# A change to a kernel

A Trainium2 kernel in raw Bass. Each change is traced through the code before it is run; then its result is given, and at the end why.

## The inputs

From the reference program:

~~~python
D_MODEL = 1024
BATCH = 1
SEQ = 256
DEPTH = 2
CHUNK = 64
N_MIXERS = 2
RMS_EPS = 1e-6
SWA_WINDOW = 128
SWA_CHUNKS = SWA_WINDOW // CHUNK
A_HEADS = 16
A_KV_HEADS = 4
A_GROUP = A_HEADS // A_KV_HEADS
A_HEAD_DIM = 64
A_Q_DIM = A_HEADS * A_HEAD_DIM
A_KV_DIM = A_KV_HEADS * A_HEAD_DIM
A_QKV_DIM = A_Q_DIM + 2 * A_KV_DIM
B_QK_HEADS = 8
B_V_HEADS = 16
B_HEAD_DIM = 128
B_QK_DIM = B_QK_HEADS * B_HEAD_DIM
B_V_DIM = B_V_HEADS * B_HEAD_DIM
B_CONV_DIM = 2 * B_QK_DIM + B_V_DIM
B_IN_DIM = B_CONV_DIM + B_V_DIM + 2 * B_V_HEADS
CONV_WIDTH = 4
D_FF_DENSE = 2816
N_EXPERTS = 8
TOP_K = 2
D_FF_EXPERT = 3584
kernel_name = 'hybrid_swa_sink_gdn_moe_trunk'
_drawn_inputs = setup_inputs
def setup_inputs(seed: int = 0) -> dict:
    key = jax.random.key(seed)
    ks = jax.random.split(key, 24)
    n_a = (DEPTH + 1) // 2
    n_b = DEPTH // 2
    f32 = jnp.float32
    def w(k, shape, fan_in):
        return jax.random.normal(k, shape, f32) * (fan_in ** -0.5)
    dt = jnp.exp(jax.random.uniform(ks[9], (n_b, B_V_HEADS), f32, np.log(1e-3), np.log(1e-1)))
    return {
        'x': jax.random.normal(ks[0], (BATCH, SEQ, D_MODEL), f32),
        'norm_g': 1.0 + 0.02 * jax.random.normal(ks[1], (DEPTH, 2, D_MODEL), f32),
        'final_norm_g': 1.0 + 0.02 * jax.random.normal(ks[2], (D_MODEL,), f32),
        'attn_w_qkv': w(ks[3], (n_a, D_MODEL, A_QKV_DIM), D_MODEL),
        'attn_b_qkv': 0.02 * jax.random.normal(ks[4], (n_a, A_QKV_DIM), f32),
        'attn_sinks': 0.5 * jax.random.normal(ks[5], (n_a, A_HEADS), f32),
        'attn_w_o': w(ks[6], (n_a, A_Q_DIM, D_MODEL), A_Q_DIM),
        'dn_w_in': w(ks[7], (n_b, D_MODEL, B_IN_DIM), D_MODEL),
        'dn_conv_w': w(ks[8], (n_b, CONV_WIDTH, B_CONV_DIM), CONV_WIDTH),
        'dn_a_log': jnp.log(jax.random.uniform(ks[10], (n_b, B_V_HEADS), f32, 1.0, 16.0)),
        'dn_dt_bias': dt + jnp.log(-jnp.expm1(-dt)),
        'dn_norm_g': 1.0 + 0.02 * jax.random.normal(ks[11], (n_b, B_HEAD_DIM), f32),
        'dn_w_o': w(ks[12], (n_b, B_V_DIM, D_MODEL), B_V_DIM),
        'ffn_w_gate': w(ks[13], (n_a, D_MODEL, D_FF_DENSE), D_MODEL),
        'ffn_w_up': w(ks[14], (n_a, D_MODEL, D_FF_DENSE), D_MODEL),
        'ffn_w_down': w(ks[15], (n_a, D_FF_DENSE, D_MODEL), D_FF_DENSE),
        'moe_w_router': w(ks[16], (n_b, D_MODEL, N_EXPERTS), D_MODEL),
        'moe_w_gate': w(ks[17], (n_b, N_EXPERTS, D_MODEL, D_FF_EXPERT), D_MODEL),
        'moe_w_up': w(ks[18], (n_b, N_EXPERTS, D_MODEL, D_FF_EXPERT), D_MODEL),
        'moe_w_down': w(ks[19], (n_b, N_EXPERTS, D_FF_EXPERT, D_MODEL), D_FF_EXPERT),
    }
def setup_inputs(seed=0):
    import zlib
    import numpy as np
    out = dict(_drawn_inputs(seed))
    spreads = {}
    factors = {}
    for name, (base, spread) in spreads.items():
        noise = np.random.default_rng([zlib.crc32(name.encode()), seed]).standard_normal(out[name].shape)
        drawn = base * np.exp(spread * noise) if base else spread * noise
        out[name] = jnp.asarray(drawn.astype(out[name].dtype))
    for name, factor in factors.items():
        out[name] = (out[name] * factor).astype(out[name].dtype)
    return out
~~~

## The kernel

This version passes the check below. Parts that the changes do not touch are left out, as marked.

~~~python
from contextlib import ExitStack
import numpy as np
import concourse.bass as bass
from concourse import mybir
ALU = mybir.AluOpType
ACT = mybir.ActivationFunctionType
F32 = mybir.dt.float32
F32R = mybir.dt.float32r
I32 = mybir.dt.int32
U32 = mybir.dt.uint32
AX_X = mybir.AxisListType.X
P = 128
SEQ = 256
TB = SEQ // P
# ... lines 15 to 25 left out
VH = 16
# ... lines 27 to 41 left out
def table():
    i, j = np.arange(P)[:, None], np.arange(P)[None, :]
    parts = {
        "ident": i == j,
# ... lines 46 to 55 left out
    for name, a in parts.items():
        TABLE[name] = at
        at += P
        out.append(a.astype(np.float32))
    return np.ascontiguousarray(np.concatenate(out, axis=1))
def alibi():
    slope = np.exp2(-8.0 * np.arange(1, HEADS + 1, dtype=np.float32) / HEADS)
    dist = np.abs(np.arange(CHUNK)[:, None] + CHUNK - np.arange(2 * CHUNK)[None, :]).astype(np.float32)
    a = -(slope.reshape(PAIRS, 2, 1, 1) * dist).transpose(1, 2, 0, 3).reshape(P, PAIRS, 2 * CHUNK)
    first = a.copy()
    first[:, :, :CHUNK] = -BIG
    return np.ascontiguousarray(np.stack([first, a]).astype(np.float32).reshape(2, P, PAIRS * P))
def trunk(nc, x, norm_g, final_norm_g, w_qkv, b_qkv, sinks, w_o, w_in, conv_w, a_log, dt_bias, dn_norm_g,
          dn_w_o, f_gate, f_up, f_down, w_router, e_gate, e_up, e_down, tab, ali, out):
    sems = {}
    psum = nc.alloc_psum_tensor("banks", [P, 8 * 512], F32)
    bank = [psum[:, n * 512:(n + 1) * 512] for n in range(8)]
    products = psum[:, 0:TILES * 512].rearrange("p (t c) -> p t c", t=TILES)
    first_products = psum[:, 5 * 512:(5 + TILES) * 512].rearrange("p (t c) -> p t c", t=TILES)
    base = (nc.sbuf_base + 63) // 64 * 64
    KB = 1024
    def at(name, n, kb, dt=F32, parts=P):
        return nc.alloc_sbuf_tensor_at(name, [parts, n], dt, offset=base + int(kb * KB))
    raw = at("raw", RAW * PANEL, 0)
    whi = at("whi", SPLIT * PANEL, 48, F32R)
    wlo = at("wlo", SPLIT * PANEL, 72, F32R)
    ring = [at(f"ring{n}", PANEL, kb) for n, kb in enumerate((96, 104, 24, 32, 40, 0, 8, 16, 48, 72, 56, 80, 64, 88))]
    xhi = at("xhi", 2048, 96, F32R)
    xlo = at("xlo", 2048, 104, F32R)
    X = at("X", TB * D, 112)[:, :].rearrange("p (b d) -> p b d", b=TB)
    tabs = at("tabs", 10 * P, 120)
    par = at("par", 964, 128)
    S = at("S", GH * BH, 131.875)[:, :].rearrange("p (h d) -> p h d", h=GH)
    W0 = 133.875
    squares = at("squares", TB * D, W0 + 4)[:, :].rearrange("p (b d) -> p b d", b=TB)
    qkv = at("qkv", TB * QKV, W0 + 12)[:, :].rearrange("p (b d) -> p b d", b=TB)
    qT = at("qT", HEADS * SEQ, W0 + 24)[0:HD, :].rearrange("p (n h q) -> p n h q", n=NCH, h=HEADS)
    kT = at("kT", KV_HEADS * (CHUNK + SEQ), W0 + 40)[0:HD, :].rearrange("p (h t) -> p h t", h=KV_HEADS)
    abias = at("abias", 2 * PAIRS * P, W0 + 45)[:, :].rearrange("p (n f) -> p n f", n=2)
    bqkv = at("bqkv", QKV, W0 + 53)
    sc = [at(f"sc{n}", PAIRS * P, W0 + kb) for n, kb in enumerate((59, 63, 4, 8))]
    att = at("att", 5 * NCH * 8, W0 + 0)
    pT = at("pT", PAIRS * P, W0 + 67)[:, :].rearrange("p (j c) -> p j c", j=PAIRS)
    vsh = at("vsh", 2 * 256, W0 + 71)[:, :].rearrange("p (n f) -> p n f", n=2)
    hhi = at("hhi", 512, W0 + 16, F32R)
    hlo = at("hlo", 512, W0 + 18, F32R)
    sil = at("sil", 512, W0 + 30)
# ... lines 103 to 109 stand in the diff
    prj_v = at("prj_v", TB * 512, W0 + 4)[:, :].rearrange("p (b d) -> p b d", b=TB)
    attnT, wT = eight("attnT", 28), eight("wT", 32)
    cvall = at("cvall", 8 * SEQ, W0 + 36)[:, :].rearrange("p (n f) -> p n f", n=8)
    qdecT, ktail = eight("qdecT", 36), eight("ktail", 40)
    qk = eight("qk", 44)
    vb = eight("vb", 48)
    qkT = eight("qkT", 52)
    A = eight("A", 56)
    EB, T = eight("EB", 60), eight("T", 60)
    E, TT = eight("E", 64), eight("TT", 64)
    gm = eight("gm", 68)
    Ac = [at(f"Ac{n}", 8 * 64, W0 + kb)[:, :].rearrange("p (n f) -> p n f", n=8) for n, kb in enumerate((52, 54))]
    Ec = at("Ec", 8 * 64, W0 + 10)[:, :].rearrange("p (n f) -> p n f", n=8)
    Tc = at("Tc", GH * P, W0 + 8)[:, :].rearrange("p (h f) -> p h f", h=GH)
    Pc = at("Pc", GH * 64, W0 + 68)[:, :].rearrange("p (h f) -> p h f", h=GH)
    vnew = at("vnew", GH * BH, W0 + 0)[:, :].rearrange("p (h d) -> p h d", h=GH)
    osq = at("osq", 512, W0 + 8)
    otmp = [at(f"otmp{b}", 512, W0 + kb) for b, kb in enumerate((10, 2))]
    h2hi = at("h2hi", TB * D, W0 + 0, F32R)[:, :].rearrange("p (b d) -> p b d", b=TB)
    h2lo = at("h2lo", TB * D, W0 + 8, F32R)[:, :].rearrange("p (b d) -> p b d", b=TB)
    sel = at("sel", TB * P, W0 + 20, F32R)[:, :].rearrange("p (b s) -> p b s", b=TB)
    sel32 = at("sel32", TB * P, W0 + 21)[:, :].rearrange("p (b s) -> p b s", b=TB)
    picked = at("picked", D, W0 + 16)
    rowcol = at("rowcol", 4, W0 + 30.125)
    next_rows = at("next_rows", 2 * TILES, W0 + 30.25, I32)
    gather_rows = next_rows[:, TILES:2 * TILES]
    scatter_rows = at("scatter_rows", TILES, W0 + 30.3125, I32)
    dest = at("dest", TB * TURNS, W0 + 30.5)[:, :].rearrange("p (b e) -> p b e", b=TB)
    tilerow = at("tilerow", TB * TURNS * 2 * TILES, W0 + 30.75)[:, :].rearrange("p (b e t) -> p b e t", b=TB, t=2 * TILES)
    over1, over2, pos32 = (at(n_, TB * (TURNS + 1), W0 + kb)[:, :].rearrange("p (b e) -> p b e", b=TB)
                           for n_, kb in (("over1", 32), ("over2", 32.25), ("pos32", 32.5)))
    h2_rows = nc.dram_tensor("h2_rows", [SEQ, D], F32).ap()
    y_rows = nc.dram_tensor("y_rows", [2 * SEQ + P, D], F32).ap()
    xg_rows = at("xg", KT * SLOTS, W0 + 22)
    xg = xg_rows[:, :].rearrange("p (t k s) -> p t k s", t=TILES, k=KT)
    ylast = at("ylast", TILES * 256, W0 + 26)
    yrow = at("yrow", TILES * 256, W0 + 33)
    zeros = at("zeros", D, W0 + 0)
    chosen = at("chosen", 2 * TB * D, W0 + 0)[:, :].rearrange("p (k b d) -> p k b d", k=2, b=TB)
    esil = at("esil", TILES * 512, W0 + 36)[:, :].rearrange("p (t c) -> p t c", t=TILES)
    ehid = at("ehid", TILES * 256, W0 + 57)
    ehT = [at(f"ehT{n}", TILES * 256, W0 + 60 + 3 * n) for n in range(2)]
    selr = at("selr", TB * TILES * P, W0 + 54)[:, :].rearrange("p (b t s) -> p b t s", b=TB, t=TILES)
    selTr = at("selTr", TB * TILES * P, W0 + 66)
    late = at("late", 2 * P, W0 + 70)
    iota32, dump = late[:, 0:P], late[:, P:P + 2 * TILES]
    hTf = at("hTf", KT * SEQ, W0 + 34)[:, :].rearrange("p (k t) -> p k t", k=KT)
# ... lines 157 to 174 left out
    g32, beta, gc, egc, ebeta, etail, sa, sb_ = (small(2 * VH) for _ in range(8))
# ... lines 176 to 184 left out
    own, earlier = ranks[:, 0:3 * NE], ranks[:, 3 * NE:6 * NE]
# ... lines 186 to 192 left out
    ident = tb_("ident")
    with ExitStack() as ctx:
        def sem(name):
            if name not in sems:
                sems[name] = ctx.enter_context(nc.semaphore(name))
            return sems[name]
# ... lines 199 to 303 left out
        def _(sp):
            x_rows = x[0].rearrange("(b p) d -> p b d", p=P)
            sp.dma_start(ident, tab[:, 0:P]).then_inc(ident_loaded, 16)
# ... lines 307 to 402 left out
        def _(pool):
            pool.memset(halfneg, -0.5).then_inc(sem("pool_const"), 1)
            pool.wait_ge(sem("pool_const"), 1)
            def rsqrt(dst, src, n, asked, count, scale):
                pool.wait_ge(sem(asked), count)
                pool.tensor_scalar(src, src, scale, EPS, ALU.mult, ALU.add).then_inc(sem("mean_ready"), 1)
                powers[0] += 1
                pool.wait_ge(sem("mean_ready"), powers[0])
                pool.tensor_tensor(dst, src, halfneg[:, 0:n], ALU.pow).then_inc(sem("rs_ready"), 1)
            powers = [0]
            def spread_g(g):
                for b in range(TB):
                    f_ = g32[:, b * VH + g * GH:b * VH + g * GH + GH].unsqueeze(2).broadcast_to([P, GH, P])
                    c_ = tb_("tri").unsqueeze(1).broadcast_to([P, GH, P])
                    i = pool.tensor_tensor(gm[:, 4 * b:4 * b + 4, :], c_, f_, ALU.mult)
                i.then_inc(sem("gm_ready"), 1)
            rsqrt(rs, ms, 2, "ms_ready", 1, 1.0 / D)
            for n in range(NCH - 1):
                s3 = sc[n][:, :].rearrange("p (j k) -> p j k", j=PAIRS)
                pool.wait_ge(sem("sums_ready"), n + 1)
                pool.tensor_tensor(s3, s3, rsum[n].unsqueeze(2).broadcast_to([P, PAIRS, P]), ALU.mult)\
                    .then_inc(sem("probs_ready"), 1)
            for m in range(1, 3):
                rsqrt(rs, ms, 2, "ms_ready", m + 1, 1.0 / D)
            pool.wait_ge(sem("x_ready"), 2)
            pool.memset(zeros[:, :], 0.0).then_inc(sem("pool_const"), 1)
            pool.wait_ge(sem("pool_const"), 2)
            for n in range(4):
                pool.dma_start(y_rows[n * P:(n + 1) * P, :], zeros[:, :]).then_inc(sem("y_stored"), 16)
            pool.wait_ge(sem("gate_dve"), 2)
            pool.wait_ge(tab_loaded, 16)
            spread_g(0)
            pool.wait_ge(sem("y_stored"), 64)
            def scaled(g, src0, dst, fac):
                for b in range(TB):
                    s_ = qk[:, 4 * b + src0:4 * b + src0 + 2, :].unsqueeze(2).broadcast_to([P, 2, 2, P])
                    f_ = fac[:, b * VH + g * GH:b * VH + g * GH + GH].rearrange("p (k r) -> p k r", r=2)
                    f_ = f_.unsqueeze(3).broadcast_to([P, 2, 2, P])
                    d_ = dst[:, 4 * b:4 * b + 4, :].rearrange("p (k r) f -> p k r f", r=2)
                    i = pool.tensor_tensor(d_, s_, f_, ALU.mult)
                i.then_inc(sem("scaled"), 1)
            def even_columns(g, lv):
                if lv >= 3:
                    pool.wait_ge(sem("P_psum"), (g * (LEVELS - 1) + lv - 2) * 2)
                pool.tensor_copy(of_blocks(Ac[lv % 2], lv, None), of_blocks(A, lv, 0)).then_inc(sem("Ac_ready"), 1)
            for g in range(GROUPS):
                rsqrt(r8, ss8, 8, "qk_sums", g + 1, 1.0)
                pool.wait_ge(sem("decay_ready"), g + 1)
                for b in range(TB):
# ... lines 452 to 461 stand in the diff
                scaled(g, 2, kbe, ebeta)
                scaled(g, 2, ktail, etail)
                for lv in range(3, LEVELS - 1):
                    even_columns(g, lv)
                pool.wait_ge(sem("z_ready"), g + 1)
                for b in range(TB):
                    z_ = group_part(g)[:, b, :].rearrange("p (h d) -> p h d", h=GH)
                    i = pool.tensor_tensor(z_, z_, ngain[:, :].unsqueeze(1).broadcast_to([P, GH, BH]), ALU.mult)
                i.then_inc(sem("zg_ready"), 1)
                if g + 1 < GROUPS:
                    pool.wait_ge(sem("dTT_psum"), 2 * (LEVELS - 1) * (g + 1))
                    spread_g(g + 1)
                for b in range(TB):
                    rsqrt(r8[:, 4 * b:4 * b + 4], ss8[:, 4 * b:4 * b + 4], 4, "sq_ready", 2 * g + 1 + b, 1.0 / BH)
            rsqrt(rs, ms, 2, "ms_ready", 4, 1.0 / D)
            pool.wait_ge(sem("h2_ready"), TB)
            pool.dma_start(h2_rows.rearrange("(b p) d -> p b d", p=P), H3).then_inc(sem("rows_gathered"), 16)
            pool.wait_ge(sem("rows_gathered"), 16)
            def body(it, last):
                pool.wait_ge(sem("yrow_ready"), it + 1)
                pool.wait_ge(sem("scatter_rows_ready"), it + 1)
                pool.wait_ge(sem("pool_const"), it * 2 + 2)
                pool.tensor_tensor(rowcol[:, 3:4], halfneg[:, 0:1], halfneg[:, 1:2], ALU.mult).then_inc(sem("pool_const"), 1)
                for t in range(TILES):
                    pool.indirect_dma_start(y_rows.rearrange("r (q c) -> (r q) c", q=4),
                                            bass.IndirectOffsetOnAxis(ap=scatter_rows[:, t:t + 1].bitcast(U32), axis=0),
                                            yrow[:, t * 256:(t + 1) * 256], None).then_inc(sem("y_stored"), 16)
                if not last:
                    pool.wait_ge(sem("numbers_read"), it + 2)
                    pool.wait_ge(sem("pool_const"), it * 2 + 3)
                    pool.tensor_tensor(rowcol[:, 3:4], halfneg[:, 0:1], halfneg[:, 1:2], ALU.mult).then_inc(sem("pool_const"), 1)
                    for t in range(TILES):
                        pool.indirect_dma_start(picked[:, t * 256:(t + 1) * 256], None, h2_rows.rearrange("r (q c) -> (r q) c", q=4),
                                                bass.IndirectOffsetOnAxis(ap=gather_rows[:, t:t + 1].bitcast(U32), axis=0))\
                            .then_inc(sem("rows_gathered"), 16)
            pool.wait_ge(sem("npass_ready"), 1)
            final = last_turn(pool)
            with pool.Fori(0, final) as it:
                body(it, False)
            body(final, True)
            pool.wait_ge(sem("y_stored"), final * 48 + 112)
            pool.wait_ge(sem("pool_const"), final * 2 + 3)
            pool.tensor_tensor(rowcol[:, 3:4], halfneg[:, 0:1], halfneg[:, 1:2], ALU.mult).then_inc(sem("pool_const"), 1)
            pool.dma_start(chosen, y_rows[0:2 * SEQ, :].rearrange("(k b p) d -> p k b d", b=TB, p=P)).then_inc(sem("chosen_loaded"), 16)
            rsqrt(rs, ms, 2, "ms_ready", 5, 1.0 / D)
        @block.scalar
        def _(act):
# ... lines 509 to 513 left out
            def hi(n, v):
# ... lines 515 to 517 left out
                if v == 0:
                    act.copy(whi[:, PANEL // 2:PANEL], raw[:, PANEL // 2:PANEL]).then_inc(hi_ready, 1)
                    return
                act.copy(slot(whi, n, SPLIT), slot(raw, n, RAW)).then_inc(hi_ready, 1)
# ... lines 522 to 538 left out
            act.copy(whi[:, 0:PANEL // 2], raw[:, 0:PANEL // 2]).then_inc(sem("first_half_hi"), 1)
# ... lines 540 to 545 left out
            act.copy(vsh[HD:P, 0, :], qkv[0:HD, 0, QKV - 256:])
            act.copy(vsh[0:HD, 1, :], qkv[HD:P, 0, QKV - 256:])
            act.copy(vsh[HD:P, 1, :], qkv[0:HD, 1, QKV - 256:]).then_inc(sem("vsh_ready"), 1)
            hi_panels.upto(4)
            def heads_sb(f0, f1, step):
                for f in range(f0, f1, step):
                    act.wait_ge(sem("head_psum"), f + 1)
                    act.copy(head_dst(f), head_src(f)).then_inc(sem("head_sb"), 1)
# ... lines 554 to 559 left out
            def exps(n):
                act.wait_ge(sem("max_ready"), n + 1)
                act.activation(es[n], es[n], ACT.Exp)
                for j in range(PAIRS):
                    s_ = sc[n][:, j * P:(j + 1) * P]
                    i = act.activation(s_, s_, ACT.Exp, bias=nm[n][:, j:j + 1], scale=1.0)
                i.then_inc(sem("exp_ready"), 1)
            def probs_T(n):
# ... lines 568 to 570 left out
                for h in range(2):
                    i = act.copy(pT[:, 4 * h:4 * h + 4, :], bank[h].rearrange("p (j c) -> p j c", j=4))
                i.then_inc(sem("pT_ready"), 1)
            def attended_hi(n):
                act.wait_ge(sem("oT_psum"), n + 1)
                o_ = bank[2 + n % 2].rearrange("p (j t) -> p j t", j=PAIRS)
                act.copy(xhi[:, :].rearrange("p (j t) -> p j t", j=PAIRS)[:, :, n * CHUNK:(n + 1) * CHUNK], o_)\
# ... lines 578 to 595 left out
            for c in range(FCH + 1):
                if c < FCH:
# ... lines 598 to 605 left out
                    act.copy(hhi[:, :], bank[2]).then_inc(sem("hhi_ready"), 1)
# ... lines 607 to 609 left out
            act.copy(hhi[:, 0:256], wba[:, :]).then_inc(sem("wba_hi"), 1)
# ... lines 611 to 613 left out
            act.copy(hid[0:2 * VH, 0:SEQ], bank[4][0:2 * VH, 0:SEQ]).then_inc(sem("baT_ready"), 1)
            act.wait_ge(sem("rs_ready"), 3)
            act.wait_ge(loads, 48)
            act.activation(alog, alog, ACT.Exp)
            act.wait_ge(sem("ba_ready"), 1)
            act.activation(beta.rearrange("p (b h) -> p b h", b=TB),
                           ba.rearrange("p (b n) -> p b n", b=TB)[:, :, 0:VH], ACT.Exp, scale=-1.0)\
                .then_inc(sem("gate_act"), 1)
            act.wait_ge(sem("gate_dve"), 1)
            link(act.activation(sb_, sb_, ACT.Exp, scale=-1.0))
            act.activation(sb_, sb_, ACT.Ln, bias=1.0).then_inc(sem("gate_act"), 1)
            def gate_sums():
                act.wait_ge(sem("gates_psum"), 3)
                act.activation(egc, bank[5][:, 0:32], ACT.Exp)
                act.copy(gc, bank[5][:, 0:32]).then_inc(sem("gate_act"), 1)
                act.wait_ge(sem("gate_dve"), 3)
                act.activation(etail, etail, ACT.Exp).then_inc(sem("gate_act"), 1)
            def four(n):
                return bank[n].rearrange("p (n f) -> p n f", n=4)
            def projected(g, part):
                act.wait_ge(panel_used, PROJ[g, 2 * part + 1] + 1)
                for b in range(TB):
                    i = act.activation((group_part(g), prj_v)[part][:, b, :], bank[6 + b], ACT.Copy, scale=rs[:, b:b + 1])
                i.then_inc(sem(("prj_qk_ready", "prj_v_ready")[part]), 1)
            def outputs_hi(g):
                for f in range(2):
                    act.wait_ge(sem("on_psum"), 2 * g + f + 1)
                    act.copy(onhi[:, f * 512:(f + 1) * 512], bank[f]).then_inc(sem("onhi_ready"), 1)
            for part in range(2):
                hi_panels.upto(P_IN + 2 * part + 3)
                projected(0, part)
                hi_panels.upto(P_IN + 2 * part + 4)
                if part == 1:
                    gate_sums()
            hi_panels.upto(LIST[0] + 1)
            for g in range(GROUPS):
                more = g + 1 < GROUPS
                def ahead(place):
                    hi_panels.upto(LIST[g] + AHEAD[g][place] - 1)
                for t in range(8):
                    if t % 4 == 0:
                        act.wait_ge(sem("ch_psum"), 2 * g + t // 4 + 1)
                    act.activation(cvall[:, t, :], conv_src(t), ACT.Copy, scale=tap(g, t, 3)).then_inc(sem("tap_ready"), 1)
                act.wait_ge(sem("z_scaled"), g + 1)
                act.activation(group_part(g), group_part(g), ACT.Silu).then_inc(sem("z_ready"), 1)
                if g:
                    outputs_hi(g - 1)
                else:
                    hi_panels.upto(LIST[0] + 2)
                act.wait_ge(sem("conv_ready"), 2 * g + 1)
                act.activation(cvall[:, 0:4, :], cvall[:, 0:4, :], ACT.Silu).then_inc(sem("convs_ready"), 1)
                ahead(0)
                act.wait_ge(sem("back_psum"), 2 * g + 1)
                for b in range(TB):
                    i = act.activation(qkT[:, 4 * b:4 * b + 4, :], four(4 + b), ACT.Square)
                i.then_inc(sem("qk_squares"), 1)
                for b in range(TB):
                    i = act.copy(qk[:, 4 * b:4 * b + 4, :], four(4 + b))
                i.then_inc(sem("qk_ready"), 1)
                act.wait_ge(sem("conv_ready"), 2 * g + 2)
# ... lines 674 to 679 stand in the diff
                act.wait_ge(sem("qkT_psum"), g + 1)
# ... lines 681 to 690 stand in the diff
                    if lv < LEVELS - 1:
                        for q in range(2):
                            act.wait_ge(*((sem("TT_ready"), 4 * (u - 1) + 2 * q + 2) if lv > 1 else (sem("TT0_ready"), 2 * g + 2)))
                            for b in range(TB):
                                n_ = slice(4 * b + 2 * q, 4 * b + 2 * q + 2)
                                i = act.copy(of_blocks(Ec[:, n_, :], lv, None), of_blocks(TT[:, n_, :], lv, 0))
                            i.then_inc(sem("Ec_ready"), 1)
                    for q in range(2):
                        act.wait_ge(sem("T_psum"), 2 * u + q + 1)
                        act.copy(Tc[:, 2 * q:2 * q + 2, :], bank[q][:, 0:256].rearrange("p (h f) -> p h f", h=2))\
                            .then_inc(sem("T_ready"), 1)
                    if more and lv == 1:
                        projected(g + 1, 1)
                    ahead(2 + lv)
                act.wait_ge(sem("wT_psum"), g + 1)
                for b in range(TB):
                    i = act.copy(wT[:, 4 * b:4 * b + 4, :], four(4 + b))
                i.then_inc(sem("wT_ready"), 1)
                for b in range(TB):
                    act.wait_ge(sem("v_psum"), g * TB + b + 1)
                    act.copy(vnew, bank[2].rearrange("p (h d) -> p h d", h=GH)).then_inc(sem("v_ready"), 1)
                    act.wait_ge(sem("o_psum"), g * TB + b + 1)
                    for h in range(GH):
                        i = act.activation(osq[:, h * P:(h + 1) * P], bank[b][:, h * P:(h + 1) * P], ACT.Square,
                                           accum_out=ss8[:, 4 * b + h:4 * b + h + 1])
                    i.then_inc(sem("sq_ready"), 1)
                    if b == 0:
                        ahead(9)
            outputs_hi(GROUPS - 1)
            hi_panels.upto(P_MOE - 1)
            for j in range(4):
                act.wait_ge(sem("hT_psum"), 13 + j)
                act.copy(hTf[:, 2 * j:2 * j + 2, :], bank[j].rearrange("p (k t) -> p k t", k=2)).then_inc(sem("hTf_ready"), 1)
            for b in range(TB):
                act.wait_ge(sem("h2_ready"), b + 1)
                act.copy(h2hi[:, b, :], H3[:, b, :]).then_inc(sem("h2hi_ready"), 1)
            def silu(used, wide_, src=products):
                n_ = 512 if wide_ else 256
                act.wait_ge(panel_used, used)
                act.activation(esil[64:P, :, 0:n_], src[0:64, :, 0:n_], ACT.Silu).then_inc(sem("esil_ready"), 1)
            def picked_rows(done):
                for h in range(2):
                    act.wait_ge(sem("pick_psum"), done + (h + 1))
                    act.copy(picked[:, h * 512:(h + 1) * 512], bank[6 + h]).then_inc(sem("picked_ready"), 1)
            def gathered_sb():
                for h in range(2):
                    act.wait_ge(sem("gath_psum"), h + 1)
                    rows_ = bank[6 + h].rearrange("p (k s) -> p k s", k=4)[:, :, 0:SLOTS]
                    act.copy(xg[:, :, 4 * h:4 * h + 4, :].rearrange("p t k i -> p k t i"),
                             rows_.rearrange("p k (t i) -> p k t i", t=TILES)).then_inc(sem("xg_ready"), 1)
            def output_row(used, dst, name):
                act.wait_ge(panel_used, used)
                act.copy(dst[:, 0:512], bank[3])
                act.copy(dst[:, 512:768], bank[4][:, 0:256]).then_inc(sem(name), 1)
            def body(it, last):
# ... lines 746 to 750 left out
                if last:
                    act.wait_ge(sem("selT_psum"), 1)
                    act.copy(selTr[:, 0:512], bank[6])
                    act.copy(selTr[:, 512:768], bank[7][:, 0:256]).then_inc(sem("selT_ready"), 1)
# ... lines 755 to 760 left out
            act.activation(e2[:, 0:2], e2[:, 0:2], ACT.Exp).then_inc(sem("route_act"), 1)
# ... lines 762 to 773 left out
        def _(dve):
# ... lines 775 to 848 left out
            def summed(n):
# ... lines 850 to 856 left out
                else:
                    link(i)
                    dve.tensor_tensor(s3, s3, rsum[n].unsqueeze(2).broadcast_to([P, PAIRS, P]), ALU.mult)\
# ... lines 860 to 912 left out
            twice = lambda t: t.unsqueeze(1).broadcast_to([P, TB, VH])
# ... lines 914 to 924 left out
            dve.scalar_tensor_tensor(out=ebeta, in0=beta, scalar=-1.0, in1=egc, op0=ALU.mult, op1=ALU.mult)
# ... lines 926 to 931 left out
            dve.tensor_tensor(w3, w3, gcol[:, 3 * KT:4 * KT].unsqueeze(2).broadcast_to([P, KT, NE]), ALU.mult)
# ... lines 933 to 963 left out
            for g in range(GROUPS):
# ... lines 965 to 973 left out
                dve.tensor_reduce(ss8, qkT, AX_X, ALU.add).then_inc(sem("qk_sums"), 1)
                dve.wait_ge(sem("R_psum"), g + 1)
                for b in range(TB):
                    col = gc[:, b * VH + g * GH:b * VH + g * GH + GH].unsqueeze(2).broadcast_to([P, GH, P])
# ... lines 978 to 980 left out
                i.then_inc(sem("dec_ready"), 1)
# ... lines 982 to 985 left out
                dve.tensor_tensor(qk, qk, r8.unsqueeze(2).broadcast_to([P, 8, P]), ALU.mult).then_inc(sem("qkn_ready"), 1)
                dve.wait_ge(sem("back_psum"), 2 * g + 2)
                for b in range(TB):
                    be = beta[:, b * VH + g * GH:b * VH + g * GH + GH].unsqueeze(2).broadcast_to([P, GH, P])
# ... lines 990 to 997 left out
                def shared(b, m):
                    kk = bank[2 + b].rearrange("p (k m f) -> p k m f", k=2, m=2)[:, :, m, :]
                    return kk.unsqueeze(2).broadcast_to([P, 2, 2, P])
# ... lines 1001 to 1006 left out
                level0 = tb_("level0").unsqueeze(1).broadcast_to([P, GH, P])
                eye = ident.unsqueeze(1).broadcast_to([P, GH, P])
# ... lines 1009 to 1021 left out
                for lv in range(1, LEVELS):
                    u = g * (LEVELS - 1) + lv - 1
                    for q in range(2):
                        dve.wait_ge(sem("P_psum"), 2 * u + q + 1)
                        p_ = bank[2 + q][:, 0:128].rearrange("p (h f) -> p h f", h=2)
                        if lv < LEVELS - 1:
                            same = tb_(f"level{lv}")[:, 0:64].unsqueeze(1).broadcast_to([P, 2, 64])
# ... lines 1029 to 1034 left out
                    for q in range(2):
                        dve.wait_ge(sem("dTT_psum"), 2 * u + q + 1)
                        for b in range(TB):
                            d_ = of_blocks(bank[2 + 2 * b + q][:, 0:128].rearrange("p (h f) -> p h f", h=2), lv, None)
                            t_ = of_blocks(TT[:, 4 * b + 2 * q:4 * b + 2 * q + 2, :], lv, 1)
                            dve.tensor_tensor(t_, t_, d_, ALU.subtract).then_inc(sem("TT_ready"), 1)
# ... lines 1041 to 1043 left out
                for b in range(TB):
# ... lines 1045 to 1051 left out
                    link(dve.tensor_tensor(o3, bank[b].rearrange("p (h d) -> p h d", h=GH),
                                           r8[:, 4 * b:4 * b + 4].unsqueeze(2).broadcast_to([P, GH, BH]), ALU.mult))
# ... lines 1054 to 1131 left out
            def next_turn_rows(turn, count, numbers):
                dve.wait_ge(sem("numbers_psum"), count)
                e_ = numbers[:, 0:TURNS * 2 * TILES].rearrange("p (e t) -> p e t", t=2 * TILES)[:, bass.ds(turn, 1), :]
                return dve.scalar_tensor_tensor(out=next_rows[:, :].unsqueeze(1), in0=e_, scalar=4.0, in1=dump.unsqueeze(1),
# ... lines 1136 to 1194 left out
            lists = ((0, dest), (TILES, rowcol[:, 0:TB].unsqueeze(2).broadcast_to([P, TB, TURNS])))
# ... lines 1196 to 1243 left out
        def _(pe):
# ... lines 1245 to 1296 left out
            def transposed(h_, norm):
                for j in range(4):
# ... lines 1299 to 1302 left out
                    for kk in range(2):
                        for b in range(TB):
                            k = 2 * j + kk
                            i = pe.transpose(bank[j][:, kk * SEQ + b * P:kk * SEQ + (b + 1) * P],
                                             h_[:, b, k * P:(k + 1) * P], ident)
# ... lines 1308 to 1315 left out
            pe.transpose(bank[4][:, 0:4 * KT], grow[:, :], ident[0:4 * KT, 0:4 * KT])
            pe.transpose(bank[4][:, 4 * KT:4 * KT + P], cwrow[:, :], ident).then_inc(sem("rows_psum"), 1)
            transposed(X, 0)
            keep_clock(12, bank[7])
            def heads_T(f0, f1):
                for f in range(f0, f1):
                    if f >= 4:
                        pe.wait_ge(sem("head_sb"), f - 3)
                    for m in range(2):
                        col = (HEADS + 2 * f + m) * HD if f < 2 else (2 * f - 4 + m) * HD
                        for b in range(TB):
                            i = pe.transpose(bank[f % 4][0:HD, m * SEQ + b * P:m * SEQ + (b + 1) * P],
                                             qkv[:, b, col:col + HD], ident)
# ... lines 1329 to 1348 left out
            def probs_T(c):
                pe.wait_ge(*((sem("probs_ready"), c + 1) if c < NCH - 1 else (sem("last_probs_ready"), 1)))
                for j in range(PAIRS):
                    i = pe.transpose(bank[j // 4][:, j % 4 * P:(j % 4 + 1) * P], sc[c][:, j * P:(j + 1) * P], ident)
# ... lines 1353 to 1397 left out
            for c in range(FCH + 1):
# ... lines 1399 to 1404 left out
                if c < FCH:
                    pe.wait_ge(sem("hid_ready"), c + 1)
                    for k in range(2):
                        for b in range(TB):
                            i = pe.transpose(bank[2][:, k * SEQ + b * P:k * SEQ + (b + 1) * P],
                                             hid[:, b * 256 + k * P:b * 256 + (k + 1) * P], ident)
# ... lines 1411 to 1422 left out
            def beta_decay_T():
                pe.wait_ge(sem("baT_ready"), 1)
                for b in range(TB):
                    i = pe.transpose(bank[4][:, SEQ + b * 2 * VH:SEQ + (b + 1) * 2 * VH], hid[0:2 * VH, b * P:(b + 1) * P],
                                     ident[0:2 * VH, 0:2 * VH])
# ... lines 1428 to 1476 left out
            def outputs_T(g):
                pe.wait_ge(sem("o_done"), TB * (g + 1))
                for f in range(2):
                    for kk in range(2):
                        for b in range(TB):
                            i = pe.transpose(bank[f][:, kk * SEQ + b * P:kk * SEQ + (b + 1) * P],
                                             group_part(g)[:, b, (2 * f + kk) * P:(2 * f + kk + 1) * P], ident)
# ... lines 1484 to 1493 left out
                    gate_sums()
            pe.wait_ge(sem("gate_act"), 4)
            for g in range(GROUPS):
                done = [0]
                def filling(place):
                    for k in range(done[0], FILLED[g][place]):
                        if g == 0:
                            project(1, k)
                        elif g == GROUPS - 1:
                            output_between(g - 1, k)
                        elif k in (4, 5, 10, 11):
                            output_between(g - 1, k - 4 if k < 6 else k - 8)
                        else:
                            project(g + 1, k if k < 4 else k - 2 if k < 10 else k - 4)
                    done[0] = max(done[0], FILLED[g][place])
                for half in range(2):
                    pe.wait_ge(sem(("prj_qk_ready", "prj_v_ready")[half]), g + 1)
                    for t in range(4 * half, 4 * half + 4):
                        src = (group_part(g), prj_v)[half]
                        for b in range(TB):
                            i = pe.transpose(conv_src(t)[:, b * P:(b + 1) * P], src[:, b, t % 4 * P:(t % 4 + 1) * P], ident)
                    i.then_inc(sem("ch_psum"), 1)
                filling(0)
                if g == GROUPS - 1:
                    pe.wait_ge(sem("z_scaled"), GROUPS)
                    keep_clock(5, bank[6])
                if g:
                    outputs_T(g - 1)
                filling(1)
                if g == GROUPS - 1:
                    keep_clock(14, bank[6])
                pe.wait_ge(sem("convs_ready"), 2 * g + 1)
                for t in range(4):
                    for b in range(TB):
                        i = pe.transpose(bank[4 + b][:, t * P:(t + 1) * P], cvall[:, t, b * P:(b + 1) * P], ident)
                i.then_inc(sem("back_psum"), 1)
                filling(2)
                pe.wait_ge(sem("gm_ready"), g + 1)
                if g:
                    pe.wait_ge(sem("onlo_ready"), 2 * g)
                for b in range(TB):
                    i = pe.matmul(bank[b], tb_("ones"), gm[:, 4 * b:4 * b + 4, :], start=True, stop=True)
                i.then_inc(sem("R_psum"), 1)
                pe.wait_ge(sem("convs_ready"), 2 * g + 2)
                for t in range(4):
                    for b in range(TB):
                        i = pe.transpose(bank[2 + b][:, t * P:(t + 1) * P], cvall[:, 4 + t, b * P:(b + 1) * P], ident)
                i.then_inc(sem("back_psum"), 1)
# ... lines 1542 to 1547 stand in the diff
                i.then_inc(sem("qkT_psum"), 1)
                filling(4)
                pe.wait_ge(sem("qkT_ready"), g + 1)
                pe.wait_ge(sem("vb_ready"), g + 1)
                for b in range(TB):
                    for kh in range(2):
                        kq = qkT[:, 4 * b:4 * b + 4, :].rearrange("p (m k) f -> p k m f", m=2)[:, kh]
# ... lines 1555 to 1564 stand in the diff
                    for h in range(GH):
# ... lines 1566 to 1572 stand in the diff
                    for q in range(2):
                        if lv == 1:
                            pe.wait_ge(sem("TT0_ready"), 2 * g + 2)
                        else:
                            pe.wait_ge(sem("TT_ready"), 4 * (u - 1) + 2 * q + 2)
                        if lv < LEVELS - 1:
                            pe.wait_ge(sem("Ac_ready"), g * (LEVELS - 2) + lv)
                        for h in (2 * q, 2 * q + 1):
                            for b in range(TB):
                                i = pe.matmul(bank[2 + q][64 * b:64 * b + 64, h % 2 * 64:(h % 2 + 1) * 64],
                                              (Ac[lv % 2] if lv < LEVELS - 1 else A)[:, 4 * b + h, 0:64],
                                              of_blocks(TT[:, 4 * b + h:4 * b + h + 1, :], lv, 1), start=True, stop=True)
                        i.then_inc(sem("P_psum"), 1)
                        if lv < LEVELS - 1:
                            pe.wait_ge(sem("Ec_ready"), 2 * (g * (LEVELS - 2) + lv - 1) + q + 1)
                        for h in (2 * q, 2 * q + 1):
                            for b in range(TB):
                                i = pe.matmul(bank[q][64 * b:64 * b + 64, h % 2 * P:(h % 2 + 1) * P],
                                              (Ec if lv < LEVELS - 1 else TT)[:, 4 * b + h, 0:64], ident, start=True, stop=True)
                        i.then_inc(sem("T_psum"), 1)
                    filling(6 + lv)
                    for q in range(2):
                        pe.wait_ge(sem("P_ready"), 2 * u + q + 1)
                        pe.wait_ge(sem("T_ready"), 2 * u + q + 1)
                        for h in (2 * q, 2 * q + 1):
                            for b in range(TB):
                                k_ = slice(64 * b, 64 * b + 64)
                                i = pe.matmul(bank[2 + 2 * b + q][:, h % 2 * 64:(h % 2 + 1) * 64], Tc[k_, h, :], Pc[k_, h, :],
# ... lines 1601 to 1607 stand in the diff
                i.then_inc(sem("wT_psum"), 1)
                filling(13)
                for b in range(TB):
                    pe.wait_ge(*((sem("S_ready"), g + 1) if b else (sem("wT_ready"), g + 1)))
                    for h in range(GH):
                        o_ = bank[2][:, h * P:(h + 1) * P]
                        m = 4 * b + h
                        i = pe.matmul(o_, TT[:, m, :], vb[:, m, :], start=True, stop=b == 0)
                        if b:
                            i = pe.matmul(o_, wT[:, m, :], S[:, h, :], start=False, stop=True)
                    i.then_inc(sem("v_psum"), 1)
                    pe.wait_ge(sem("v_ready"), g * TB + b + 1)
                    if b == 0:
                        for h in range(GH):
                            i = pe.matmul(bank[3][:, h * P:(h + 1) * P], ktail[:, h, :], vnew[:, h, :], start=True, stop=True)
                        i.then_inc(sem("s_psum"), 1)
                    for h in range(GH):
                        o_ = bank[b][:, h * P:(h + 1) * P]
                        m = 4 * b + h
                        i = pe.matmul(o_, attnT[:, m, :], vnew[:, h, :], start=True, stop=b == 0)
                        if b:
                            i = pe.matmul(o_, qdecT[:, m, :], S[:, h, :], start=False, stop=True)
                    i.then_inc(sem("o_psum"), 1)
            pe.wait_ge(sem("outputs_added"), 2 * (GROUPS - 1))
            keep_clock(14, bank[6])
            outputs_T(GROUPS - 1)
            keep_clock(4, bank[6])
            pe.wait_ge(sem("onlo_ready"), 2 * GROUPS)
            for i in range(4):
                output(GROUPS - 1, i, bank[4 + 2 * (i % 2) + i // 2])
            transposed(X, 3)
            pe.wait_ge(sem("router_ready"), 1)
            for k in range(KT):
                if k % 2 == 0:
                    pe.wait_ge(sem("hTf_ready"), k // 2 + 1)
                for b in range(TB):
                    i = pe.matmul(bank[6 + b][:, 0:NE], hTf[:, k, b * P:(b + 1) * P], wr[:, k * NE:(k + 1) * NE],
                                  start=k == 0, stop=k == KT - 1)
            i.then_inc(sem("gates_psum"), 1)
            keep_clock(13, bank[1])
            pe.wait_ge(sem("masks_ready"), 1)
            pe.matmul(bank[0][:, 0:3 * NE], tb_("tri"), own, start=True, stop=False)
            pe.matmul(bank[0][:, 0:3 * NE], tb_("ones"), earlier, start=False, stop=True).then_inc(sem("gates_psum"), 1)
            keep_clock(8, bank[1])
            pe.wait_ge(sem("h2lo_ready"), TB)
            def token_tile(first, t, q, width):
                at_ = t * width
# ... lines 1655 to 1700 left out
            def gather():
                by_block = picked[:, :].rearrange("p (r k) -> p k r", k=KT)
                for h in range(2):
                    pe.wait_ge(sem("picked_ready"), 2)
                    for k in range(4):
                        i = pe.transpose(bank[6 + h][:, k * P:(k + 1) * P], by_block[:, 4 * h + k], ident)
                    i.then_inc(sem("gath_psum"), 1)
            def body(it, last, first=False):
# ... lines 1709 to 1713 left out
                if last:
                    pe.wait_ge(sem("selr_ready"), 1)
                    for t in range(TILES):
                        for b in range(TB):
                            k = t * TB + b
                            i = pe.transpose(bank[6 + k // 4][:, k % 4 * P:(k % 4 + 1) * P], selr[:, b, t, :], ident)
# ... lines 1720 to 1788 left out
~~~

## The check

Each version is built for the chip and then run in the instruction-level simulator with its race detector on. The run must end, and the outputs must be finite and agree with the reference within bounds. A version can fail by a data race, a semaphore race, a deadlock, NaN or inf, wrong values, a read of memory that it has not written, or a refusal by the build. The simulator fills memory that was never written with NaN and refuses most reads of bytes that still belong to an earlier tile. The race detector takes semaphore waits and drains, with what follows from them, as order. Queue order serves between TensorE's matmuls and transposes, except in the row-tile case below; on another engine it does not order a compute instruction's write after an earlier compute instruction's read, whatever the distance. It also counts as data races, when nothing orders them, two engines on one PSUM bank and 32-partition quadrant, reads included; two matmuls from different row tiles of one tiling mode into one bank and quadrant; and two Pool instructions in which different Q7 cores both read or both write the same 16 partitions, the cores being counted from each operand's start partition. A wait on an engine's compute instruction covers its earlier compute instructions. Most reads of SBUF or PSUM bytes last written under another tensor's name are refused, padding included.

## Change 1, to the kernel above

~~~diff
--- before.py
+++ after.py
@@ -103,7 +103,7 @@
     hid = at("hid", 512, W0 + 32)
     def eight(name, kb):
         return at(name, 8 * P, W0 + kb)[:, :].rearrange("p (n f) -> p n f", n=8)
-    kbe, qdec = eight("kbe", 0), eight("qdec", 4)
+    kbe = eight("kbe", 0)
     oall = [at(f"oall{n}", TB * 512, W0 + 12 + 4 * n)[:, :].rearrange("p (b d) -> p b d", b=TB) for n in range(2)]
     onhi = at("onhi", 4 * SEQ, W0 + 20, F32R)
     onlo = at("onlo", 4 * SEQ, W0 + 24, F32R)
@@ -452,10 +452,16 @@
                     be = beta[:, b * VH + g * GH:b * VH + g * GH + GH].unsqueeze(2).broadcast_to([P, GH, P])
                     i = pool.tensor_tensor(EB[:, 4 * b:4 * b + 4, :], E[:, 4 * b:4 * b + 4, :], be, ALU.mult)
                 i.then_inc(sem("EB_ready"), 1)
-                pool.wait_ge(sem("qkn_ready"), g + 1)
-                scaled(g, 0, qdec, egc)
                 pool.wait_ge(sem("EB_ready"), g + 1)
                 pool.tensor_tensor(E, E, tb_("tri").unsqueeze(1).broadcast_to([P, 8, P]), ALU.mult).then_inc(sem("masked"), 1)
+                pool.wait_ge(sem("qkT_ready"), g + 1)
+                pool.wait_ge(sem("eR_ready"), g + 1)
+                for b in range(TB):
+                    d_ = qdecT[:, 4 * b:4 * b + 4, :].rearrange("p (k r) f -> p k r f", r=2)
+                    q_ = qkT[:, 4 * b:4 * b + 2, :].unsqueeze(2).broadcast_to([P, 2, 2, P])
+                    i = pool.tensor_tensor(d_, d_, q_, ALU.mult)
+                i.then_inc(sem("qdT_ready"), 1)
+                pool.wait_ge(sem("qdT_ready"), g + 1)
                 pool.wait_ge(sem("A_ready"), g + 1)
                 even_columns(g, 1)
                 even_columns(g, 2)
@@ -674,6 +680,10 @@
                 act.activation(cvall[:, 4:8, :], cvall[:, 4:8, :], ACT.Silu).then_inc(sem("convs_ready"), 1)
                 if more:
                     projected(g + 1, 0)
+                act.wait_ge(sem("R_psum"), g + 1)
+                for b in range(TB):
+                    i = act.activation(qdecT[:, 4 * b:4 * b + 4, :], four(b), ACT.Exp)
+                i.then_inc(sem("eR_ready"), 1)
                 act.wait_ge(sem("dec_ready"), g + 1)
                 act.activation(E, E, ACT.Exp).then_inc(sem("decay_ready"), 1)
                 ahead(1)
@@ -681,10 +691,6 @@
                 for b in range(TB):
                     i = act.copy(qkT[:, 4 * b:4 * b + 4, :], four(b))
                 i.then_inc(sem("qkT_ready"), 1)
-                act.wait_ge(sem("qdT_psum"), g + 1)
-                for b in range(TB):
-                    i = act.copy(qdecT[:, 4 * b:4 * b + 4, :], four(4 + b))
-                i.then_inc(sem("qdT_ready"), 1)
                 ahead(2)
                 for lv in range(1, LEVELS):
                     u = g * (LEVELS - 1) + lv - 1
@@ -1542,6 +1548,7 @@
                 filling(3)
                 pe.wait_ge(sem("qkn_ready"), g + 1)
                 pe.wait_ge(sem("dec_ready"), g + 1)
+                pe.wait_ge(sem("eR_ready"), g + 1)
                 for b in range(TB):
                     for t in range(4):
                         i = pe.transpose(bank[b][:, t * P:(t + 1) * P], qk[:, 4 * b + t, :], ident)
@@ -1555,10 +1562,6 @@
                         i = pe.matmul(bank[2 + b][:, kh * 256:(kh + 1) * 256], qkT[:, 4 * b + 2 + kh, :], kq,
                                       start=True, stop=True)
                 i.then_inc(sem("kk_psum"), 1)
-                pe.wait_ge(sem("scaled"), 3 * g + 1)
-                for m in range(8):
-                    i = pe.transpose(bank[4 + m // 4][:, m % 4 * P:(m % 4 + 1) * P], qdec[:, m, :], ident)
-                i.then_inc(sem("qdT_psum"), 1)
                 filling(5)
                 for b in range(TB):
                     pe.wait_ge(sem("T0_ready"), 2 * g + b + 1)
@@ -1566,7 +1569,6 @@
                         i = pe.transpose(bank[b][:, h * P:(h + 1) * P], T[:, 4 * b + h, :], ident)
                     i.then_inc(sem("TT0_psum"), 1)
                 filling(6)
-                pe.wait_ge(sem("qdT_ready"), g + 1)
                 pe.wait_ge(sem("attn_ready"), g + 1)
                 for lv in range(1, LEVELS):
                     u = g * (LEVELS - 1) + lv - 1
@@ -1601,7 +1603,8 @@
                                               start=True, stop=True)
                         i.then_inc(sem("dTT_psum"), 1)
                 pe.wait_ge(sem("TT_ready"), 4 * (LEVELS - 1) * (g + 1))
-                pe.wait_ge(sem("scaled"), 3 * g + 3)
+                pe.wait_ge(sem("scaled"), 2 * g + 2)
+                pe.wait_ge(sem("qdT_ready"), g + 1)
                 pe.wait_ge(sem("vb_ready"), g + 1)
                 for m in range(8):
                     i = pe.matmul(bank[4 + m // 4][:, m % 4 * P:(m % 4 + 1) * P], kbe[:, m, :], TT[:, m, :], start=True, stop=True)
~~~

### Trace

1. The diff, hunk by hunk.
 - `qdec` (W0+4, 4 KiB) is no longer allocated; `kbe` stays at W0+0.
 - Pool: `scaled(g, 0, qdec, egc)` and its `qkn_ready` wait go. After the `masked` product, Pool waits `qkT_ready` and `eR_ready`, multiplies `qdecT` in place by the q half of `qkT`, increments `qdT_ready` and waits on it.
 - ACT: after `R_psum`, a new `Exp` from banks 0 and 1 into `qdecT`, then `eR_ready`.
 - ACT: the copy of banks 4 and 5 into `qdecT`, with its `qdT_psum` wait, goes.
 - PE: a wait on `eR_ready` before the qk transposes into banks 0 and 1.
 - PE: the `qdec` transposes into banks 4 and 5, and their `scaled` wait, go.
 - PE: the `qdT_ready` wait before the levels goes.
 - PE: before the wT matmuls, `scaled` drops from `3 * g + 3` to `2 * g + 2`, and a `qdT_ready` wait is added.

2. Is the value the same? The R matmul is `pe.matmul(bank[b], tb_("ones"), gm[...])` with `gm = tri * g32`. Column j of head h therefore holds the sum over p of tri[p,j]·g32[p,h] in every partition, which is the running gate sum of token j. `egc` is `Exp` of the gate sums, one per token on partitions. `Exp` of R puts that factor on the free axis, where the transposed layout needs it. The multiplier `qkT[:, 4 * b:4 * b + 2, :]` repeated over r gives head order (k r), as `scaled` did for `qk[:, 4*b+0 : 4*b+2]`. Whether the left-out gate lines give `gc` the same triangle was not printed, but R and `gc` meet in the decay step. No fault in value shows.

3. Space and aliasing. `qdecT` lies at W0+36 to 40, over `cvall[:, 0:4]`. Is that half still being read when ACT writes `Exp`? PE transposes `cvall[:, t]` for t = 0..3 before `R_psum`, on one queue. ACT waits `R_psum` at g+1, and a wait on an engine's compute instruction covers its earlier compute instructions. The half t = 4..7, read after R, lies at W0+40 to 44, under `ktail`, not `qdecT`. `ktail` is written after `qkT_ready`, which follows PE's second `back_psum`. This closes.

4. Previous group: `qdecT` is read in the `o_psum` matmuls of b = 1. At group g+1, ACT first writes `cvall` after `ch_psum`, which PE increments after those matmuls. This closes.

5. Pool's new product. `d_` and `q_` are SBUF, so Pool may reach them. The two b's touch disjoint slices. `d_` is written by ACT under the name `qdecT` and ordered by `eR_ready`; `q_` is written by ACT as `qkT` and ordered by `qkT_ready`. `Ac0` and `Ac1` (W0+52, 54) overlay `qkT`, and `even_columns` writes them later; `pool.wait_ge(sem("qdT_ready"), g + 1)` orders that write after the read. PE's reads of `qkT` for kk precede `A_ready`. This closes.

6. Counts of `scaled`. Per group there are now two calls: `kbe` and `ktail`. For g = 0 the wait is 2, and for g = 1 it is 4: the second call of each group. The removed `qkn_ready` wait had also protected `scaled(g, 2, kbe, ebeta)`, which reads `qk`. PE waits `qkn_ready` before the transposes, then increments `qkT_psum`; ACT waits on that and increments `qkT_ready`; Pool waits on that. The order survives. `qdT_psum` has no printed waiter left.

7. Deadlock. ACT already waited for `dec_ready`, which needs `R_psum`, at this point of its queue, so waiting `R_psum` there asks nothing new of PE. PE's `eR_ready` wait follows the R matmul and depends only on ACT reaching that `Exp`. Pool's `qkT_ready` needs `qkn_ready` and PE's transposes, neither of which needs a Pool increment placed later than `masked`. No cycle shows.

8. Removed `qdT_ready` wait before the levels. It guarded ACT's read of banks 4 and 5, which is gone. The remaining ACT readers there, `qk_squares` and `qk_ready`, precede ACT's `convs_ready` at 2g+2, which PE awaits. This closes.

9. Who else reads banks 0 and 1 after `R_psum`? DVE has `dve.wait_ge(sem("R_psum"), g + 1)` and then a loop over b with `col = gc...`, ending in `i.then_inc(sem("dec_ready"), 1)`. The instruction itself is among left-out lines, but the wait on `R_psum`, the gate column and PE's wait on `dec_ready` before overwriting banks 0 and 1 show that it reads `bank[b]`. ACT's new lines are `act.wait_ge(sem("R_psum"), g + 1)` and `act.activation(qdecT[...], four(b), ACT.Exp)`, also on `bank[b]`, over all 128 partitions.

10. Is there an order between them? ACT's wait for `dec_ready` comes after its `Exp`, not before. DVE has no `eR_ready` wait, since no hunk touches DVE. For g = 0, once `R_psum` reaches 1 both engines may start on bank 0. The Trainium skill (PSUM page) says any two different engines on one bank and quadrant at once collide, ScalarE read with VectorE read included, and that the hardware does not arbitrate.

11. Could an older wait order them by chance? Before the `Exp`, ACT waits `conv_ready` at 2g+2, and, when `more`, the panel in `projected(g + 1, 0)`. The first would help only if DVE finished its second half of convolutions after the decay subtraction. The printed DVE order puts `qk_sums` and the R step after left-out lines 965 to 973; where `conv_ready` is incremented is not printed. The panel wait does not exist at g = `GROUPS - 1`, where `more` is false. In the other direction, DVE's `qk_sums` needs ACT's `qk_squares`, which precedes the `Exp`, so it does not place the `Exp` before the DVE read. No printed line orders the two reads.

12. Forecast: the values, counts, aliases and waits on the Pool and PE side hold. The fault expected first is the pair of unordered reads of banks 0 and 1 by ACT (`Exp` into `qdecT`) and DVE (the decay step), both released by `R_psum`. That is a PSUM bank conflict, reported as a data race in the first group. The remaining doubt is an order hidden in the left-out DVE lines.

Verdict before the run: it fails with a data race (chance of passing: 19 in 100).

### Result

The version failed with a data race.

~~~text
PsumBankConflict: PSUM bank conflict (core 0): Activation READ(banks) and the earlier DVE READ(banks) both use PSUM bank 0, partitions 0-31, and nothing orders them: the earlier instruction is DVE instruction #217 and engine Activation is only synchronized with DVE instructions through #215.
Prior Instruction I-2483 : DVE TensorTensor wait:S[R_psum]>=1 out=[dt.float32@E_106_set:[[1024, 128], [1, 512]]] in=[dt.float32@banks_set:[[4096, 128], [1, 512]], dt.float32@par_70_set+420:[[964, 128], [1, 4], [0, 128]]] op=AluOpType.subtract 
Current Instruction I-1511 : ACT Activation wait:S[R_psum]>=1 out=[dt.float32@qdecT_98_set:[[1024, 128], [1, 512]]] in=[dt.float32@banks_set:[[4096, 128], [1, 512]], 0, 1, 0] func=ActivationFunctionType.Exp 
~~~

## Trying a fix

Step 9 found this fault: Activation I-1511 is the `Exp` into `qdecT`, and DVE I-2483 is the decay subtract into `E`. Both wait only for `R_psum` and read bank 0, partitions 0-31; ACT is synchronized through DVE #215, not #217. Waiting for `dec_ready` before the `Exp` orders them.

~~~diff
--- before.py
+++ after.py
@@ -682,8 +682,8 @@
                     projected(g + 1, 0)
                 act.wait_ge(sem("R_psum"), g + 1)
+                act.wait_ge(sem("dec_ready"), g + 1)
                 for b in range(TB):
                     i = act.activation(qdecT[:, 4 * b:4 * b + 4, :], four(b), ACT.Exp)
                 i.then_inc(sem("eR_ready"), 1)
-                act.wait_ge(sem("dec_ready"), g + 1)
                 act.activation(E, E, ACT.Exp).then_inc(sem("decay_ready"), 1)
                 ahead(1)
~~~

The `dec_ready` increment sits after the DVE loop over both blocks, so its wait covers the reads of banks 0 and 1. PE still waits for `eR_ready` before it overwrites them. No count or space changes, and `dec_ready` needs nothing from the moved `Exp`, so no cycle appears. The first fault stopped the run early, so a second one around `qdecT` or the left-out lines remains possible, though the printed waits look complete. Chance of passing: 84 in 100.

The patched version passed the check.

The run confirms that `dec_ready` ahead of the `Exp` orders the two reads and that no second fault was hidden; the patched version was not run on a chip. The patch cures the fault and gives up the overlap of ACT's `Exp` with DVE's subtract. The kept `R_psum` wait adds no order, since `dec_ready` follows from it. A DVE wait on `eR_ready` before its subtract is another place, untested.

## Why change 1 failed

The rule comes from the check's statement: two engines on one PSUM bank and 32-partition quadrant conflict when nothing orders them, reads included. Before the change, no printed ACT line read banks 0 and 1 between `R_psum` and `dec_ready`; ACT's next printed read of them stood behind `qkT_psum`, which PE raised after its own `dec_ready` wait.

A chip would be harmed if the reads overlap: the PSUM page measured ScalarE-read with VectorE-read raising `PSUM_COLLISION`, with colliding readers mostly getting wrong data.

The trace in hindsight. Steps 9 and 10 decided it, and both hold. Step 9 inferred the DVE read, whose own line is left out, from the printed waits and the gate column; the message settles it as a subtract on `banks`. Step 11's doubt, whether an earlier wait such as `conv_ready` orders the two, is settled as well: no earlier wait of ACT covers that subtract.

Step 6 says that `qdT_psum` has no printed waiter left; its only printed increment was removed too, so nothing hangs on it. Step 2 left the triangle behind `gc` open; the patched version keeps the same `Exp` of R and passes, which settles it for the simulator.

To carry over. When a change adds an engine's read of a PSUM bank, check that waits, direct or through other engines, order it against every other engine's access to the same bank and quadrant. A shared wait on the producer does not order two readers, and two reads can collide as well.
